# A change to a kernel

A Trainium2 kernel in raw Bass. Each change is traced through the code before it is run; then its result is given, and at the end why.

## The inputs

From the reference program:

~~~python
D_MODEL = 1024
BATCH = 1
SEQ = 1024
DEPTH = 1
N_HEADS_A = 8
N_KV_HEADS_A = 2
HEAD_DIM_A = 64
GROUP_A = N_HEADS_A // N_KV_HEADS_A
N_IDX_HEADS = 4
IDX_DIM = 64
TOPK_MAX = 256
N_HEADS_B = 8
Q_LORA = 384
KV_LORA = 256
NOPE_DIM = 64
ROPE_DIM = 32
V_DIM_B = 64
ROPE_THETA = 10000.0
D_FF = 4 * D_MODEL
PLE_DIM = 256
Q_BLOCK = 128
EPS = 1e-6
IN_SIZES = (
    N_HEADS_A * HEAD_DIM_A,
    N_KV_HEADS_A * HEAD_DIM_A,
    N_KV_HEADS_A * HEAD_DIM_A,
    N_IDX_HEADS * IDX_DIM,
    IDX_DIM,
    N_IDX_HEADS,
    Q_LORA,
    KV_LORA,
    ROPE_DIM,
    D_MODEL,
    D_MODEL,
)
D_IN = sum(IN_SIZES)
kernel_name = "hybrid_dsa_mla_gated_block"
_drawn_inputs = setup_inputs
def setup_inputs(seed: int = 0) -> dict:
    key = jax.random.key(seed)
    ks = jax.random.split(key, 20)
    x = jax.random.normal(ks[0], (BATCH, SEQ, D_MODEL), jnp.float32)
    p = jax.random.normal(ks[1], (DEPTH, BATCH, SEQ, PLE_DIM), jnp.float32)
    offsets = jax.random.randint(ks[2], (BATCH, 1), 0, 4096, dtype=jnp.int32)
    positions = (jnp.arange(SEQ, dtype=jnp.int32)[None, :] + offsets).astype(jnp.int32)
    L = DEPTH
    return {
        "x": x,
        "p": p,
        "positions": positions,
        "g_mix": _gain(ks[3], (L, D_MODEL)),
        "w_in": _dense(ks[4], (L, D_MODEL, D_IN), D_MODEL),
        "g_cq": _gain(ks[5], (L, Q_LORA)),
        "w_uq": _dense(ks[6], (L, Q_LORA, N_HEADS_B * (NOPE_DIM + ROPE_DIM)), Q_LORA),
        "g_ckv": _gain(ks[7], (L, KV_LORA)),
        "w_ukv": _dense(ks[8], (L, KV_LORA, N_HEADS_B * (NOPE_DIM + V_DIM_B)), KV_LORA),
        "w_pa": _dense(ks[9], (L, N_HEADS_A * HEAD_DIM_A, D_MODEL), N_HEADS_A * HEAD_DIM_A),
        "w_pb": _dense(ks[10], (L, N_HEADS_B * V_DIM_B, D_MODEL), N_HEADS_B * V_DIM_B),
        "w_out": _dense(ks[11], (L, D_MODEL, D_MODEL), D_MODEL),
        "g_mlp": _gain(ks[12], (L, D_MODEL)),
        "w_ff1": _dense(ks[13], (L, D_MODEL, D_FF), D_MODEL),
        "w_ff2": _dense(ks[14], (L, D_FF, D_MODEL), D_FF),
        "g_ple": _gain(ks[15], (L, D_MODEL)),
        "w_ple_gate": _dense(ks[16], (L, D_MODEL, D_MODEL), D_MODEL),
        "w_ple": _dense(ks[17], (L, PLE_DIM, D_MODEL), PLE_DIM),
        "g_final": _gain(ks[18], (D_MODEL,)),
    }
def setup_inputs(seed=0):
    import zlib
    import numpy as np
    out = dict(_drawn_inputs(seed))
    spreads = {}
    factors = {'g_cq': 8.0, 'g_ckv': 8.0, 'g_mlp': 3.407, 'g_ple': 8.0, 'g_final': 2.895}
    for name, (base, spread) in spreads.items():
        noise = np.random.default_rng([zlib.crc32(name.encode()), seed]).standard_normal(out[name].shape)
        drawn = base * np.exp(spread * noise) if base else spread * noise
        out[name] = __import__('jax').numpy.asarray(drawn.astype(out[name].dtype))
    for name, factor in factors.items():
        out[name] = (out[name] * factor).astype(out[name].dtype)
    return out
~~~

## The kernel

This version passes the check below. Parts that the changes do not touch are left out, as marked.

~~~python
from contextlib import ExitStack
import concourse.bass as bass
from concourse import mybir
P = 128
F32 = mybir.dt.float32
F32R = mybir.dt.float32r
BF16 = mybir.dt.bfloat16
I32 = mybir.dt.int32
ALU = mybir.AluOpType
ACT = mybir.ActivationFunctionType
AXIS = mybir.AxisListType
HEADS, HEAD_DIM = 8, 64
KV_HEADS_A = 2
IDX_HEADS = 4
TOPK = 256
NOPE, ROPE = 64, 32
THETA = 10000.0
# ... lines 18 to 21 left out
SCALE_B = (NOPE + ROPE) ** -0.5
# ... lines 23 to 27 left out
KT, WCOL = 4, 256
class Place:
# ... lines 30 to 35 stand in the diff
        self.start = (self.slabs, self.groups, self.turns)
    def end(self, trips):
        now = (self.slabs, self.groups, self.turns)
        assert tuple(n - s for n, s in zip(now, self.start)) == self.per, (now, self.start, self.per)
        self.slabs, self.groups, self.turns = (n + p * (trips - 1) for n, p in zip(now, self.per))
# ... lines 41 to 50 stand in the diff
        self.slabs += slabs
        if turn or not slabs:
            self.turns += 1
            done = ("turn", self.value(self.turns, self.per[2]))
        else:
            done = ("slab", self.value(self.slabs, self.per[0]))
        return n % 2, done, self.value(n // 2, per // 2), self.value(n // 2 + 1, per // 2)
def build(nc, x, p, positions, g_mix, w_in, g_cq, w_uq, g_ckv, w_ukv, w_pa, w_pb, w_out, g_mlp, w_ff1, w_ff2,
          g_ple, w_ple_gate, w_ple, g_final, out):
    _, S, D = x.shape
    FF = w_ff1.shape[2]
    QL, KVL, PL = w_uq.shape[1], w_ukv.shape[1], w_ple.shape[1]
    TT = S // P
    DT = D // P
    QT, KVT = QL // P, KVL // P
    HALF = S // 2
    HD = HEADS * HEAD_DIM
# ... lines 68 to 71 left out
    KR0 = CQ0 + QL + KVL
    G0 = KR0 + ROPE
    QB_DIM = NOPE + ROPE
    assert (S, D) == (1024, 1024) and QT == 3 and KVT == 2
    GATES_N = 2 * D // (2 * WCOL)
# ... lines 77 to 79 left out
    KEYS = [(i + 1) * P for i in range(TT)]
    SC_AT = [sum(KEYS[:i]) for i in range(TT)]
    SELECT_FROM = TOPK // P
    x2, p2, out2 = x[0], p[0, 0], out[0]
# ... lines 84 to 90 stand in the diff
        base = (nc.sbuf_base + 31) // 32 * 32
        def at(name, off, shape, dt=F32):
            return nc.alloc_sbuf_tensor_at(name, [P] + shape, dt, offset=base + off)
        W_AT, NX, R1, R2, T = 0, 24 * K, 88 * K, 136 * K, 182 * K
        MISC = 198 * K
        w_raw = [at(f"w_raw{s}", W_AT + s * 4 * K, [KT, WCOL]) for s in range(2)]
# ... lines 97 to 103 stand in the diff
        x_tok = at("x_tok", R1, [TT, D])
# ... lines 105 to 108 left out
        ckv_hi, ckv_lo = at("ckv_hi", R1, [KVT, S], F32R), at("ckv_lo", R1 + 8 * K, [KVT, S], F32R)
# ... lines 110 to 116 stand in the diff
        sc = at("sc", R2, [sum(KEYS)])
# ... lines 118 to 129 left out
        rope_a = at("rope_a", T, [S])
# ... lines 131 to 144 stand in the diff
        pick = at("pick", NX + 59 * K, [HEADS])
# ... lines 146 to 155 left out
        ident = at("ident", m, [P])
        ones = at("ones", m + 512, [P])
# ... lines 158 to 165 stand in the diff
            at0 = names.setdefault(name, (sum(v[1] for v in names.values()), n))[0]
            assert at0 + n <= COLS
            return cols[:, at0:at0 + n]
        g_cq_c, g_ckv_c = col("g_cq", QT), col("g_ckv", KVT)
        g_mlp_c, g_ple_c = col("g_mlp", DT), col("g_ple", DT)
        eps_c = col("eps")
        q_scale = col("q_scale", YT)
        inv_c = col("inv", 2)
# ... lines 174 to 176 left out
        max_c = col("max", 4)
# ... lines 178 to 187 stand in the diff
        rows = at("rows", R1 + 38 * K, [2, P])
        ps = ctx.enter_context(nc.psum_tensor("ps", [P, 8, HALF], F32))
        def bank(b, n=1):
            return ps[:, b:b + n, :].rearrange("p b n -> p (b n)")
        def tile_ps(half, j, n=1):
            return bank(4 * half + 2 * j, 2 * n)
        def sem(name):
            return ctx.enter_context(nc.semaphore(name))
        raw_loaded = [sem("raw_loaded0"), sem("raw_loaded1")]
        hi_ready, lo_ready = sem("hi_ready"), sem("lo_ready")
        slab_used, turn_done = sem("slab_used"), sem("turn_done")
        psum_free = [sem("psum_free0"), sem("psum_free1")]
# ... lines 200 to 205 left out
        ones_again = sem("ones_again")
        row_ready = sem("row_ready")
# ... lines 208 to 214 left out
        inv_copied = sem("inv_copied")
# ... lines 216 to 235 left out
        c_sum = sem("c_sum")
# ... lines 237 to 246 stand in the diff
        turned = sem("turned")
        unit_dve = sem("unit_dve")
        unit_act = sem("unit_act")
# ... lines 250 to 255 stand in the diff
        yb_hi_done = sem("yb_hi_done")
# ... lines 257 to 279 left out
        def complete(eng, done):
            eng.wait_ge(turn_done if done[0] == "turn" else slab_used, done[1])
# ... lines 282 to 296 stand in the diff
        IDX_ORDER = list(range(IDX_HEADS))
        SLOPES = [2.0 ** (-8.0 * (hd + 1) / HEADS) for hd in range(HEADS)]
        LATENTS = [(cq[:, k, :], cq_lo[:, k, :], cq_hi[:, k, :], rms_c[:, 0, :], k == 0, max(k - 1, 0), g_cq_c[:, k:k + 1])
                   for k in range(QT)]
        LATENTS += [(ckv[:, k, :], ckv_lo[:, k, :], ckv_hi[:, k, :], rms_c[:, 1, :], k == 0, QT - 1, g_ckv_c[:, k:k + 1])
# ... lines 302 to 308 stand in the diff
        N = len(STEPS)
        NB = N // 2
        BANK_BLOCKS = HALF // P
        RING = 3
        S_BANK, PV_BANK = 4, 3
        UNITS = []
        UNIT_AT = {}
# ... lines 316 to 322 stand in the diff
            for e in range(2):
# ... lines 324 to 332 left out
        for half in range(2):
# ... lines 334 to 346 left out
        def prob_t_of(n, e):
            return (prob_tb if STEPS[n][0] == "B" else prob_ta)[2 * (n % 2) + e]
# ... lines 349 to 355 stand in the diff
            return 1 + max(n for n, (b, _, q) in enumerate(STEPS) if (b, q) == (br, p))
# ... lines 357 to 359 left out
        def _(sp):
            at_ = Place()
            def load(src, nk=KT, n=WCOL):
                s, first, num, _ = at_.slab()
                if first >= 2:
                    sp.wait_ge(lo_ready, num - 1)
                sp.dma_start(w_raw[s][:, 0:nk, 0:n], src).then_inc(raw_loaded[s], 16)
            def load_kn(w, c0, n=WCOL):
                for k0 in (0, KT):
                    load(wt(w, k0, KT, c0, n), KT, n)
# ... lines 370 to 383 left out
            sp.dma_start(ka[HEAD_DIM:P, 0, :], ka[0:HEAD_DIM, 0, :]).then_inc(ka_copied, 16)
            sp.dma_start(ka[0:HEAD_DIM, 1, :], ka[HEAD_DIM:P, 1, :]).then_inc(ka_copied, 16)
            load_kn(wi, CQ0 + WCOL)
            load_kn(wi, CQ0 + 2 * WCOL, P)
            with sp.Fori(0, GATES_N) as i:
                at_.loop(i, 4, 0)
# ... lines 390 to 433 stand in the diff
                                 gates_d[bass.ds(i * 2 + br * DT, 2)].rearrange("a q n -> q a n")
                                 ).then_inc(sig_loaded, 16)
            sp.wait_ge(gate_saved, 16 * 2 * DT)
            sp.wait_ge(pv_done, NB)
# ... lines 438 to 474 left out
        def _(pool):
# ... lines 476 to 489 left out
            def lo_parts(k):
                for _ in range(k):
                    s, _, num, _ = at_.slab()
                    pool.wait_ge(hi_ready, num + 1)
                    pool.tensor_tensor(w_lo[s][:, :, :], w_raw[s][:, :, :], w_hi[s][:, :, :].bitcast(F32),
                                       ALU.subtract).then_inc(lo_ready, 1)
# ... lines 496 to 524 left out
            def lo_loop(trips, n):
                with pool.Fori(0, trips) as i:
                    at_.loop(i, n, 0)
# ... lines 528 to 540 stand in the diff
        @block.scalar
        def _(act):
            at_ = Place()
            ahead = Place()
            steps = [0]
            def link(ins):
# ... lines 547 to 555 stand in the diff
                    act.activation(w_hi[s][:, :, :], w_raw[s][:, :, :], ACT.Copy).then_inc(hi_ready, 1)
            def group(slabs=0):
                half, done, _, free = at_.group(slabs)
                complete(act, done)
                return half
# ... lines 561 to 564 left out
            for t in range(TT):
# ... lines 566 to 571 left out
                if t == 0:
                    act.wait_ge(row_ready, 1)
                act.activation(rstd_c[:, t % 2:t % 2 + 1], ss_c[:, t % 2:t % 2 + 1], ACT.Sqrt,
                               bias=eps_c, scale=1.0 / D).then_inc(row_std, 1)
                if t >= 1:
# ... lines 577 to 583 stand in the diff
            act.wait_ge(rope_arg, 2)
            link(act.activation(stage[lo:hi, :], stage[lo:hi, :], ACT.Sin, scale=inv_c[lo:hi, 1:2]))
            act.dma_start(rope_d[1], stage[lo:hi, :]).then_inc(rope_saved, 16)
            hi_parts(2)
            half = group(2)
            act.activation(qi[:, :, :].rearrange("q a n -> q (a n)"), bank(4 * half, 4), ACT.Copy).then_inc(
# ... lines 590 to 651 left out
            hi_parts(2)
# ... lines 653 to 659 stand in the diff
                for j in range(2):
                    hi_parts(2)
                    half, done, _, free = at_.group(2)
                    complete(act, done)
                    for t in range(2):
# ... lines 665 to 669 left out
                        else:
                            gate.then_inc(psum_free[half], 1)
                            freed(act, half, free)
                        act.dma_start(gates_d[bass.ds(i * 4 + n, 1)].rearrange("a q n -> q (a n)"),
                                      stage[:, :]).then_inc(gate_saved, 16)
# ... lines 675 to 709 stand in the diff
            def copy_turned(n, e):
# ... lines 711 to 838 left out
        def _(dve):
            at_ = Place()
            steps = [0]
            def link(ins):
                steps[0] += 1
                ins.then_inc(dve_step, 1)
                dve.wait_ge(dve_step, steps[0])
            def group(slabs=0, turn=False):
                half, done, _, free = at_.group(slabs, turn)
                complete(dve, done)
                return half
            dve.memset(eps_c, EPS).then_inc(row_ready, 1)
# ... lines 851 to 859 stand in the diff
            def x_lo(t):
                half, _, _, _ = at_.group()
                dve.wait_ge(n_hi_done, t + 1)
                dve.tensor_tensor(n_lo[:, :, t * P:(t + 1) * P],
                                  bank(4 * half, 2).rearrange("q (k n) -> q k n", k=DT),
# ... lines 865 to 871 stand in the diff
                link(dve.reciprocal(r, r))
                dve.scalar_tensor_tensor(x_tok[:, t, :], x_tok[:, t, :], r, gmix_row[:, :], ALU.mult,
                                         ALU.mult).then_inc(x_scaled, 1)
# ... lines 875 to 882 left out
            def distances(i):
                d = sc[:, SC_AT[i]:SC_AT[i] + KEYS[i]]
                link(dve.tensor_scalar(d, pos_f[:, 0:KEYS[i]], neg_pos[:, i:i + 1], None, ALU.add))
# ... lines 886 to 892 stand in the diff
                link(dve.tensor_scalar(turns, ang, 0.15915494309189535, quarter, ALU.mult, ALU.add))
# ... lines 894 to 896 left out
                link(dve.scalar_tensor_tensor(arg, turns, -TWO_PI_2, arg, ALU.mult, ALU.add))
# ... lines 898 to 906 stand in the diff
            dve.wait_ge(wi_copied, 1)
# ... lines 908 to 939 left out
            for f, i in enumerate(FAR):
# ... lines 941 to 951 left out
# ... lines 952 to 985 stand in the diff
                    if UNITS[u][0] == "dve":
                        k0, k1 = tiles_of(i, half)
                        if n >= 2:
                            dve.wait_ge(pv_done, n - 1)
# ... lines 990 to 1007 left out
            for n in range(N + 1):
                for e in range(2):
# ... lines 1010 to 1020 left out
                    else:
                        if n >= NB + 2:
                            dve.wait_ge(turned, turned_after(n - 2, e))
                        if n == NB and e == 0:
                            dve.wait_ge(near_masked, SELECT_FROM)
                        link(dve.tensor_tensor_reduce(prob_of(n, e)[:, 0:w], s, sc[:, SC_AT[i]:SC_AT[i] + w], 1.0,
                                                      LOWEST, ALU.subtract, ALU.max, top))
                        dve.tensor_scalar(shift, top, -SLOPES[hd], None, ALU.mult).then_inc(shift_ready, 1)
                if n == N:
# ... lines 1030 to 1036 stand in the diff
                                         pick[0:2 * HEADS, :].unsqueeze(2).to_broadcast([2 * HEADS, HEADS, HEAD_DIM])))
# ... lines 1038 to 1151 left out
        def _(pe):
            at_ = Place()
            def group():
                half, _, before, _ = at_.group()
                freed(pe, half, before)
                return half
            def product(half, tiles, slabs, moving, open_=False, first_wait=None, after=None):
                total = sum(nk for nk in slabs)
                k = 0
                for nk in slabs:
                    s, _, num, _ = at_.slab()
                    pe.wait_ge(lo_ready, num + 1)
                    for kk in range(nk):
                        if first_wait:
                            first_wait(k)
                        xh, xl = moving(k)
                        for j, (c, w) in enumerate(tiles):
                            wh, wl = w_hi[s][:, kk, c:c + w], w_lo[s][:, kk, c:c + w]
                            for wm, xm, a, z in ((wh, xh, True, False), (wh, xl, False, False), (wl, xh, False, True)):
                                for t in range(2):
                                    last = pe.matmul(bank(4 * half + 2 * j + t)[0:w, :], wm,
                                                     xm[:, t * HALF:(t + 1) * HALF],
                                                     start=(k == 0 and a), stop=(k == total - 1 and z and not open_))
                        if after:
                            after(k)
                        k += 1
                    last.then_inc(slab_used, 1)
# ... lines 1179 to 1181 left out
            def project(tiles=FULL, wait=None, moving=normed):
                half = group()
                product(half, tiles, (KT, KT), moving, first_wait=wait)
# ... lines 1185 to 1191 stand in the diff
                half = group()
# ... lines 1193 to 1231 left out
                last = pe.transpose(bank(4 * half, 2)[:, t * P:(t + 1) * P], va_features[:, t * P:(t + 1) * P], ident[:, :])
# ... lines 1233 to 1243 stand in the diff
            for c in range(2):
                for t in range(2):
# ... lines 1246 to 1290 stand in the diff
                q = slice(i * P, (i + 1) * P)
                if n == NB:
                    pe.wait_ge(prob_ready, 2 * n)
# ... lines 1294 to 1444 left out
~~~

## The check

Each version is built for the chip and then run in the instruction-level simulator with its race detector on. The run must end, and the outputs must be finite and agree with the reference within bounds. A version can fail by a data race, a semaphore race, a deadlock, NaN or inf, wrong values, a read of memory that it has not written, or a refusal by the build. The simulator fills memory that was never written with NaN and refuses most reads of bytes that still belong to an earlier tile.

## Change 1, to the kernel above

~~~diff
--- before.py
+++ after.py
@@ -30,6 +30,7 @@
     def __init__(self):
         self.slabs = self.groups = self.turns = 0
         self.i, self.per = None, (0, 0, 0)
+        self.more = [0, 0]
     def loop(self, i, slabs=0, groups=0, turns=0):
         assert slabs % 2 == 0 and groups % 2 == 0
         self.i, self.per = i, (slabs, groups, turns)
@@ -41,10 +42,11 @@
         self.i, self.per = None, (0, 0, 0)
     def value(self, first, per):
         return first if self.i is None or per == 0 else self.i * per + first
-    def slab(self):
+    def slab(self, dmas=1):
         n, per = self.slabs, self.per[0]
         self.slabs += 1
-        return n % 2, n, self.value(n, per), self.value(16 * (n // 2 + 1), 8 * per)
+        self.more[n % 2] += dmas - 1
+        return n % 2, n, self.value(n, per), self.value(16 * (n // 2 + 1 + self.more[n % 2]), 8 * per)
     def group(self, slabs=0, turn=False):
         n, per = self.groups, self.per[1]
         self.groups += 1
@@ -84,7 +86,7 @@
     wi, uq, ukv, pa, pb, wo = w_in[0], w_uq[0], w_ukv[0], w_pa[0], w_pb[0], w_out[0]
     f1, f2, pg, pw = w_ff1[0], w_ff2[0], w_ple_gate[0], w_ple[0]
     gates_d = nc.dram_tensor("gates_scratch", (2 * D // P, P, S), F32, kind="Internal").ap()
-    rope_d = nc.dram_tensor("rope_scratch", (2, ROPE, S), F32, kind="Internal").ap()
+    rope_d = nc.dram_tensor("rope_scratch", (2, P, S), F32, kind="Internal").ap()
     ctx = ExitStack()
     with ctx:
         K = 1024
@@ -97,7 +99,9 @@
         w_hi = [at(f"w_hi{s}", W_AT + (8 + s * 4) * K, [KT, WCOL], F32R) for s in range(2)]
         w_lo = [at(f"w_lo{s}", W_AT + (16 + s * 4) * K, [KT, WCOL], F32R) for s in range(2)]
         n_hi, n_lo = at("n_hi", NX, [DT, S], F32R), at("n_lo", NX + 32 * K, [DT, S], F32R)
-        qb, kvb = at("qb", NX, [HEADS, S]), at("kvb", NX + 32 * K, [HEADS, S])
+        qn, kn = at("qn", NX, [HEADS // 2, S]), at("kn", NX + 16 * K, [HEADS // 2, S])
+        qr, qr_other = at("qr", NX + 32 * K, [2, S]), at("qr_other", NX + 40 * K, [2, S])
+        vb = at("vb", NX + 48 * K, [TT, HD])
         merged_hi = at("merged_hi", NX, [DT, S], F32R)
         n2_hi, n2_lo = at("n2_hi", NX + 32 * K, [DT, S], F32R), at("n2_lo", NX, [DT, S], F32R)
         ya_hi, ya_lo = at("ya_hi", NX + 32 * K, [YT, S], F32R), at("ya_lo", NX + 48 * K, [YT, S], F32R)
@@ -110,7 +114,6 @@
         ckv, cq = at("ckv", R1 + 8 * K, [KVT, S]), at("cq", R1 + 28 * K, [QT, S])
         cq_hi, cq_lo = at("cq_hi", R1 + 16 * K, [QT, S], F32R), at("cq_lo", R1 + 28 * K, [QT, S], F32R)
         rms_c = at("rms_c", R1 + 40 * K, [2, S])
-        vb = at("vb", R1, [TT, HD])
         yb_hi, yb_lo = at("yb_hi", R1 + 16 * K, [YT, S], F32R), at("yb_lo", R1 + 32 * K, [YT, S], F32R)
         yb = at("yb", R1 + 32 * K, [YT, S])
         h = at("h", R1, [DT, S])
@@ -131,14 +134,14 @@
         rope_k = at("rope_k", T + 4 * K, [S])
         rope_r = at("rope_r", T + 8 * K, [S])
         rope_cos, rope_sin = at("rope_cos", T + 4 * K, [S]), at("rope_sin", T + 8 * K, [S])
-        swap = [at("swap0", MISC + 4 * K, [S]), at("swap1", R1 + 40 * K, [S])]
-        kr = at("kr", T + 12 * K, [S])
+        rope_t = at("rope_t", T, [S])
+        perm = at("perm", T + 12 * K, [P])
+        kr = at("kr", MISC + 4 * K, [S])
         prob_b = [at(f"prob_b{e}", T + 4 * e * K, [S]) for e in range(2)]
         prob_a = [at(f"prob_a{j}", NX + 4 * j * K, [S]) for j in range(4)]
-        prob_tb = [at(f"prob_tb{j}", off, [S]) for j, off in enumerate((T + 8 * K, T + 12 * K, R1 + 28 * K, MISC + 4 * K))]
+        prob_tb = [at(f"prob_tb{j}", off, [S]) for j, off in enumerate((T + 8 * K, T + 12 * K, R1 + 28 * K, R1))]
         prob_ta = [at(f"prob_ta{j}", NX + (32 + 4 * j) * K, [S]) for j in range(4)]
         ya = at("ya", NX + 16 * K, [YT, S])
-        sums_a = at("sums_a", NX + 58 * K + 768, [TT, HEADS])
         spread = at("spread", NX + 56 * K, [YT, 2, HEAD_DIM], F32R)
         inv_f = at("inv_f", NX + 58 * K, [TT, HEADS])
         inv_hl = at("inv_hl", NX + 58 * K + 256, [TT, 2, HEADS], F32R)
@@ -158,8 +161,8 @@
         ident_b = at("ident_b", m + 1024, [P], BF16)
         causal_b = at("causal_b", m + 1280, [P], BF16)
         small = m + 1536
-        COLS = 64
-        assert base + small + 4 * (COLS + 24) <= nc.sbuf_usable_end
+        COLS = 72
+        assert base + small + 4 * (COLS + 14) <= nc.sbuf_usable_end
         cols = at("cols", small, [COLS])
         names = {}
         def col(name, n=1):
@@ -178,10 +181,11 @@
         shift_c = col("shift", 4)
         neg_pos = col("neg_pos", TT)
         q_norm = col("q_norm", TT)
+        kv_norm = col("kv_norm", TT)
+        count_c = col("count", TT - SELECT_FROM)
         bar_i = at("bar_i", small + 4 * COLS, [TT - TOPK // P], I32)
         bar_f = bar_i.bitcast(F32)
-        count_c = at("count", small + 4 * (COLS + 8), [TT - TOPK // P])
-        drop_i = at("drop", small + 4 * (COLS + 16), [TT - TOPK // P], I32)
+        drop_i = at("drop", small + 4 * (COLS + 8), [TT - TOPK // P], I32)
         w_tok = at("w_tok", R1 + 32 * K, [TT, IDX_HEADS])
         pos_i = at("pos_i", R1 + 33 * K, [S], I32)
         pos_ci = at("pos_ci", R1 + 37 * K, [TT], I32)
@@ -237,10 +241,12 @@
         gate_ready = sem("gate_ready")
         gate_saved = sem("gate_saved")
         table_loaded = sem("table_loaded")
-        swap_loaded = [sem("swap_loaded0"), sem("swap_loaded1")]
         rope_done = sem("rope_done")
-        q_norm_turned = sem("q_norm_turned")
-        kr_copied = sem("kr_copied")
+        qr_in = sem("qr_in")
+        kr_w_loaded = sem("kr_w_loaded")
+        kr_in = sem("kr_in")
+        perm_ready = sem("perm_ready")
+        qr_copied = sem("qr_copied")
         s_ready = sem("s_ready")
         shift_ready = sem("shift_ready")
         prob_ready = sem("prob_ready")
@@ -250,6 +256,7 @@
         pv_done = sem("pv_done")
         y_copied = sem("y_copied")
         norm_ready = sem("norm_ready")
+        kv_inverted = sem("kv_inverted")
         y_norm = sem("y_norm")
         y_hi_done = sem("y_hi_done")
         y_split = sem("y_split")
@@ -282,15 +289,16 @@
         def freed(eng, half, count):
             if not isinstance(count, int) or count > 0:
                 eng.wait_ge(psum_free[half], count)
+        def flat(slab):
+            return slab[:, :, :].rearrange("q k c -> q (k c)")
         def wt(w, k0, nk, c0, n):
             return w[k0 * P:(k0 + nk) * P, :].rearrange("(k q) c -> q k c", q=P)[:, :, bass.ds(c0, n)]
         VA_GROUP = TT + 6
-        SUM_GROUP = VA_GROUP + 3 + 2 * GATES_N
-        KR_GROUP = SUM_GROUP + 1
-        LATENT_HEADS = [(kind, g) for kind in ("q", "kv", "vt") for g in range(HEADS // 2)]
-        KV_GROUP, UQ_GROUP, VT_GROUP = ([KR_GROUP + 1 + LATENT_HEADS.index((kind, g)) for g in range(HEADS // 2)]
-                                        for kind in ("kv", "q", "vt"))
-        OUT_GROUP = KR_GROUP + 1 + len(LATENT_HEADS) + DT
+        SUM_GROUP = VA_GROUP + 3
+        NORM_GROUP = SUM_GROUP + 1
+        KR_GROUP = NORM_GROUP + 1 + 2 * GATES_N
+        LATENT_GROUPS = ["kr", "q_rope", "swap_k", "q_nope", "swap_q", "q_nope", "k_nope", "k_nope", "v", "v"]
+        OUT_GROUP = KR_GROUP + len(LATENT_GROUPS) + DT
         RMS_GROUPS = (OUT_GROUP + 2 * OUT_N, OUT_GROUP + 2 * OUT_N + 2 + 6 * FFN)
         FIN_GROUP = RMS_GROUPS[1] + 1 + 4 * OUT_N
         SQ3 = 2 * OUT_N + 1
@@ -302,7 +310,6 @@
                     for k in range(KVT)]
         def free_count(g):
             return g // 2 + 1
-        ROPES = [kr] + [qb[:, hd, :] for hd in range(HEADS)]
         PAIRS = HEADS // 2
         ORDER = [(TT - 1 - g, g) for g in reversed(range(TT // 2))]
         STEPS = [(br, i, p) for br in "BA" for big, small in ORDER for p in range(PAIRS) for i in (big, small)]
@@ -316,7 +323,7 @@
         def add_unit(engine, *key):
             UNIT_AT[key] = len(UNITS)
             UNITS.append((engine, 1 + sum(1 for u in UNITS if u[0] == engine)))
-        INV_B = NB + 3
+        INV_B = NB + 4
         SPREAD_B = [INV_B + 2 + p for p in range(PAIRS)]
         for n in range(1, N + 1):
             br, i, p = STEPS[n - 1]
@@ -349,7 +356,8 @@
         def wait_copies(engine, u):
             engine.wait_ge(unit_act if UNITS[u][0] == "act" else unit_dve, UNITS[u][1])
         def sums_of(br):
-            return ones[:, 0:TT * HEADS].rearrange("q (t h) -> q t h", t=TT) if br == "B" else sums_a[:, :, :]
+            at0 = TT * HEADS * "BA".index(br)
+            return ones[:, at0:at0 + TT * HEADS].rearrange("q (t h) -> q t h", t=TT)
         def y_of(br):
             return yb if br == "B" else ya
         def y_steps(br, p):
@@ -390,44 +398,44 @@
                 for j in range(2):
                     load_kn(wi, i * (2 * WCOL) + (G0 + j * WCOL))
                 at_.end(GATES_N)
-            load_kn(wi, KR0 - NOPE, QB_DIM)
+            for k0 in range(0, DT, KT):
+                s, _, num, _ = at_.slab()
+                sp.wait_ge(lo_ready, num - 1)
+                for g in range(P // ROPE):
+                    if g == P // ROPE - 1:
+                        sp.wait_ge(kr_w_loaded, 16 * g * (k0 // KT + 1))
+                    sp.dma_start(w_raw[s][:, :, g * ROPE:(g + 1) * ROPE], wt(wi, k0, KT, KR0, ROPE)
+                                 ).then_inc(raw_loaded[s] if g == P // ROPE - 1 else kr_w_loaded, 16)
             sp.wait_ge(rope_saved, 32)
             sp.wait_ge(dist_ready, TT - SELECT_FROM)
-            lo, mid, hi = NOPE, NOPE + ROPE // 2, QB_DIM
-            sp.dma_start(rope_cos[lo:hi, :], rope_d[0]).then_inc(table_loaded, 16)
-            sp.dma_start(rope_sin[lo:hi, :], rope_d[1]).then_inc(table_loaded, 16)
-            def swap_halves(n):
-                if n >= 2:
-                    sp.wait_ge(rope_done, n - 1)
-                b = n % 2
-                sp.dma_start(swap[b][lo:mid, :], ROPES[n][mid:hi, :]).then_inc(swap_loaded[b], 16)
-                sp.dma_start(swap[b][mid:hi, :], ROPES[n][lo:mid, :]).then_inc(swap_loaded[b], 16)
-            def load_kv(g):
-                load(wt(ukv, 0, KVT, g * WCOL, WCOL), KVT)
-            def load_q(g):
-                load(wt(uq, 0, QT, g * 2 * QB_DIM, 2 * QB_DIM), QT, 2 * QB_DIM)
-            load_q(0)
-            load_q(1)
-            freed(sp, KR_GROUP % 2, free_count(KR_GROUP))
-            swap_halves(0)
+            sp.dma_start(rope_cos[:, :], rope_d[0]).then_inc(table_loaded, 16)
+            sp.dma_start(rope_sin[:, :], rope_d[1]).then_inc(table_loaded, 16)
+            s, _, num, _ = at_.slab()
+            sp.wait_ge(lo_ready, num - 1)
+            for k in range(QT):
+                sp.dma_start(w_raw[s][:, k, :].rearrange("q (h c) -> q h c", c=ROPE),
+                             uq[k * P:(k + 1) * P, :].rearrange("q (h c) -> q h c", c=QB_DIM)[:, :, NOPE:QB_DIM]
+                             ).then_inc(raw_loaded[s], 16)
             for g in range(HEADS // 2):
-                if g + 2 < HEADS // 2:
-                    load_q(g + 2)
-                else:
-                    load_kv(g - 2)
-                freed(sp, UQ_GROUP[g] % 2, free_count(UQ_GROUP[g]))
-                swap_halves(2 * g + 1)
-                if g == 3:
-                    load_kv(2)
-                swap_halves(2 * g + 2)
-            load_kv(3)
+                s, _, num, _ = at_.slab()
+                sp.wait_ge(lo_ready, num - 1)
+                for k in range(QT):
+                    sp.dma_start(w_raw[s][:, k, 0:P].rearrange("q (e c) -> q e c", c=NOPE),
+                                 uq[k * P:(k + 1) * P, :].rearrange("q (h c) -> q h c", c=QB_DIM)
+                                 [:, 2 * g:2 * g + 2, 0:NOPE]).then_inc(raw_loaded[s], 16)
+            for k in range(KVT):
+                s, _, num, _ = at_.slab()
+                sp.wait_ge(lo_ready, num - 1)
+                for side in range(2):
+                    sp.dma_start(flat(w_raw[s])[:, side * HD:(side + 1) * HD].rearrange("q (h c) -> q h c", c=NOPE),
+                                 ukv[k * P:(k + 1) * P, :].rearrange("q (h c) -> q h c", c=2 * NOPE)
+                                 [:, :, side * NOPE:(side + 1) * NOPE]).then_inc(raw_loaded[s], 16)
+            sp.wait_ge(rope_done, 3)
+            for u in range(2):
+                sp.dma_start(qr_other[HEAD_DIM:P, u, :], qr[0:HEAD_DIM, u, :]).then_inc(qr_copied, 16)
+                sp.dma_start(qr_other[0:HEAD_DIM, u, :], qr[HEAD_DIM:P, u, :]).then_inc(qr_copied, 16)
             load(wt(pb, 0, KT, 0, WCOL))
             load(wt(pa, 0, KT, 0, WCOL))
-            sp.wait_ge(rope_done, 1)
-            for g in range(HEADS // 2):
-                freed(sp, VT_GROUP[g] % 2, free_count(VT_GROUP[g]))
-                for hd in (2 * g, 2 * g + 1):
-                    sp.dma_start(kvb[lo:hi, hd, :], kr[lo:hi, :]).then_inc(kr_copied, 16)
             def load_gates(i):
                 for br in range(2):
                     sp.dma_start(sig_ab[:, br, :, :],
@@ -528,13 +536,13 @@
                     lo_parts(n)
                     at_.end(trips)
             lo_loop(GATES_N, 4)
-            lo_parts(HEADS + 2)
-            pool.wait_ge(norm_ready, 1)
-            pool.memset(ones[:, 0:TT * HEADS], 1.0).then_inc(ones_again, 1)
+            lo_parts(HEADS + 1)
             for k in range(YT):
                 pool.wait_ge(yb_hi_done, k + 1)
                 pool.tensor_tensor(yb_lo[:, k, :], yb[:, k, :], yb_hi[:, k, :].bitcast(F32),
                                    ALU.subtract).then_inc(yb_split, 1)
+            pool.wait_ge(norm_ready, 2)
+            pool.memset(ones[:, :], 1.0).then_inc(ones_again, 1)
             lo_parts(DT - 2)
             for trips, n in ((OUT_N, 4), (FFN, 8), (OUT_N, 6)):
                 lo_loop(trips, n)
@@ -547,9 +555,9 @@
                 steps[0] += 1
                 ins.then_inc(act_step, 1)
                 act.wait_ge(act_step, steps[0])
-            def hi_parts(k):
+            def hi_parts(k, dmas=1):
                 for _ in range(k):
-                    s, first, num, filled = ahead.slab()
+                    s, first, num, filled = ahead.slab(dmas)
                     act.wait_ge(raw_loaded[s], filled)
                     if first >= 2:
                         act.wait_ge(slab_used, num - 1)
@@ -577,7 +585,7 @@
                     x_hi(t - 1)
             hi_parts(2)
             x_hi(TT - 1)
-            lo, hi = NOPE, QB_DIM
+            lo, hi = 0, P
             act.wait_ge(rope_arg, 1)
             link(act.activation(rope_r[lo:hi, :], rope_r[lo:hi, :], ACT.Sin))
             act.dma_start(rope_d[0], rope_r[lo:hi, :]).then_inc(rope_saved, 16)
@@ -653,7 +661,13 @@
             half = group(2)
             latent(4, tile_ps(half, 0), half)
             latent_hi(4, half)
-            act.wait_ge(c_sum, 3)
+            half = group()
+            act.activation(rms_c[:, 0, :], tile_ps(half, 0), ACT.Sqrt, bias=eps_c, scale=1.0 / QL)
+            act.activation(rms_c[:, 1, :], tile_ps(half, 1), ACT.Sqrt, bias=eps_c, scale=1.0 / KVL).then_inc(
+                psum_free[half], 1)
+            half = group()
+            act.activation(q_norm, tile_ps(half, 0)[:, 0:TT], ACT.Copy, scale=1.0 / SCALE_B)
+            act.activation(kv_norm, tile_ps(half, 0)[:, TT:2 * TT], ACT.Copy).then_inc(psum_free[half], 1)
             with act.Fori(0, GATES_N) as i:
                 at_.loop(i, 4, 2)
                 ahead.loop(i, 4)
@@ -675,35 +689,32 @@
                         act.wait_ge(gate_saved, i * 64 + 16 * (n + 1))
                 at_.end(GATES_N)
                 ahead.end(GATES_N)
-            half = group()
-            act.activation(rms_c[:, 0, :], tile_ps(half, 0), ACT.Sqrt, bias=eps_c, scale=1.0 / QL)
-            act.activation(rms_c[:, 1, :], tile_ps(half, 1), ACT.Sqrt, bias=eps_c, scale=1.0 / KVL).then_inc(
-                psum_free[half], 1)
+            hi_parts(1, QT)
+            half = group(2)
+            act.activation(kr[:, :], tile_ps(half, 0), ACT.Copy).then_inc(kr_in, 1)
+            act.wait_ge(kr_in, 1)
+            act.sem_inc(psum_free[half], 1)
+            hi_parts(2, QT)
+            half = group(1)
+            act.activation(qr[:, :, :].rearrange("q u n -> q (u n)"), bank(4 * half, 4), ACT.Copy).then_inc(qr_in, 1)
+            act.wait_ge(qr_in, 1)
+            act.sem_inc(psum_free[half], 1)
+            at_.group()
+            for g in range(2):
+                hi_parts(2, QT if g == 0 else 2)
+                half = group(2)
+                act.activation(qn[:, 2 * g:2 * g + 2, :].rearrange("q u n -> q (u n)"), bank(4 * half, 4),
+                               ACT.Copy).then_inc(psum_free[half], 1)
+                at_.group()
+            at_.group()
+            act.wait_ge(kv_inverted, 1)
+            for g in range(2):
+                half = group(2 * g)
+                for j in range(4):
+                    t = 4 * g + j
+                    last = act.activation(vb[:, t, :], bank(4 * half + j), ACT.Copy, scale=kv_norm[:, t:t + 1])
+                last.then_inc(psum_free[half], 1)
             hi_parts(2)
-            half = group(2)
-            act.activation(kr[lo:hi, :], tile_ps(half, 0)[lo:hi, :], ACT.Copy)
-            act.wait_ge(q_norm_turned, 1)
-            act.activation(q_norm, tile_ps(half, 1)[:, 0:TT], ACT.Copy,
-                           scale=1.0 / SCALE_B).then_inc(psum_free[half], 1)
-            def values(g):
-                half = group()
-                for j in range(2):
-                    hd = 2 * g + j
-                    last = act.activation(vb[:, :, hd * HEAD_DIM:(hd + 1) * HEAD_DIM],
-                                          bank(4 * half + j).rearrange("q (t n) -> q t n", t=TT), ACT.Copy)
-                last.then_inc(psum_free[half], 1)
-            for kind, g in LATENT_HEADS:
-                if kind == "vt":
-                    values(g)
-                    continue
-                hi_parts(1)
-                if kind == "kv":
-                    at_.group(1)
-                    continue
-                half = group(1)
-                for j in range(2):
-                    last = act.activation(qb[0:QB_DIM, 2 * g + j, :], tile_ps(half, j)[0:QB_DIM, :], ACT.Copy)
-                last.then_inc(psum_free[half], 1)
             def copy_unit(u, dst, src):
                 act.wait_ge(turned, u + 1)
                 act.activation(dst, src, ACT.Copy).then_inc(unit_act, 1)
@@ -851,9 +862,10 @@
             link(dve.memset(rows[0:1, :, :], 0.0))
             half_rope = ROPE // 2
             for j in range(half_rope):
-                dve.memset(rows[0:1, 0, NOPE + j:NOPE + j + half_rope + 1:half_rope], THETA ** (-j / half_rope))
-            dve.memset(rows[0:1, 1, NOPE:NOPE + half_rope], -1.0)
-            dve.memset(rows[0:1, 1, NOPE + half_rope:QB_DIM], 1.0).then_inc(row_ready, 1)
+                dve.memset(rows[0:1, 0, j:P:half_rope], THETA ** (-j / half_rope))
+            signs = rows[0:1, 1, :].rearrange("q (g h j) -> q g h j", h=2, j=half_rope)
+            dve.memset(signs[:, :, 0, :], -1.0)
+            dve.memset(signs[:, :, 1, :], 1.0).then_inc(row_ready, 1)
             for t in range(YT):
                 for j in range(2):
                     dve.memset(q_scale[j * HEAD_DIM:(j + 1) * HEAD_DIM, t:t + 1], SCALE_A / SLOPES[2 * t + j])
@@ -865,7 +877,7 @@
                                   n_hi[:, :, t * P:(t + 1) * P].bitcast(F32), ALU.subtract).then_inc(psum_free[half], 1)
             dve.wait_ge(gains_loaded, 16)
             dve.wait_ge(col_done, 1)
-            dve.tensor_copy(inv_c[0:QB_DIM, :], bank(2)[0:QB_DIM, 0:2]).then_inc(inv_copied, 1)
+            dve.tensor_copy(inv_c, bank(2)[:, 0:2]).then_inc(inv_copied, 1)
             for t in range(TT):
                 dve.wait_ge(row_std, t + 1)
                 r = rstd_c[:, t % 2:t % 2 + 1]
@@ -886,7 +898,7 @@
                 return dve.scalar_tensor_tensor(d, d, -1.0, d, ALU.mult, ALU.max)
             for i in range(SELECT_FROM):
                 distances(i).then_inc(near_dist, 1)
-            lo, hi = NOPE, QB_DIM
+            lo, hi = 0, P
             ang, turns = rope_a[lo:hi, :], rope_k[lo:hi, :]
             link(dve.tensor_scalar(ang, pos_f[lo:hi, :], inv_c[lo:hi, 0:1], None, ALU.mult))
             for arg, quarter in ((rope_r[lo:hi, :], 0.25), (stage[lo:hi, :], 0.0)):
@@ -898,9 +910,9 @@
                 link(dve.scalar_tensor_tensor(arg, turns, -TWO_PI_3, arg, ALU.mult, ALU.add))
                 link(dve.tensor_scalar(arg, arg, quarter * 2 * 3.141592653589793, PI, ALU.add, ALU.min))
                 dve.tensor_scalar(arg, arg, -PI, None, ALU.max).then_inc(rope_arg, 1)
-            for slabs in [2] * 6 + [0] + [2] * (2 + 2 * GATES_N) + [0] + [2]:
+            for slabs in [2] * 6 + [0] + [2] * 2 + [0] * 2 + [2] * (2 * GATES_N):
                 at_.group(slabs)
-            assert at_.groups == KR_GROUP + 1
+            assert at_.groups == KR_GROUP
             dve.wait_ge(wi_done, 1)
             dve.tensor_scalar(w_tok[:, :, :].rearrange("q t h -> q (t h)"), bank(7)[:, 0:TT * IDX_HEADS],
                               (IDX_HEADS * HEAD_DIM) ** -0.5, None, ALU.mult).then_inc(wi_copied, 1)
@@ -952,34 +964,44 @@
                 link(dve.tensor_scalar(s_i, pos_f[:, 0:e], neg_pos[:, i:i + 1], None, ALU.add))
                 link(dve.scalar_tensor_tensor(s_i, s_i, -1.0, s_i, ALU.mult, ALU.max))
                 dve.scalar_tensor_tensor(s_i, work, -NEG, s_i, ALU.mult, ALU.max).then_inc(dist_ready, 1)
-            freed(dve, SUM_GROUP % 2, free_count(SUM_GROUP))
+            freed(dve, NORM_GROUP % 2, free_count(NORM_GROUP))
             link(dve.reciprocal(rms_c[:, 1, :], rms_c[:, 1, :]))
-            def rope(n):
-                rows_, sw = ROPES[n][lo:hi, :], swap[n % 2][lo:hi, :]
-                dve.wait_ge(swap_loaded[n % 2], 32 * (n // 2 + 1))
-                link(dve.tensor_tensor(sw, sw, rope_sin[lo:hi, :], ALU.mult))
-                link(dve.tensor_tensor(rows_, rows_, rope_cos[lo:hi, :], ALU.mult))
-                dve.tensor_tensor(rows_, rows_, sw, ALU.add).then_inc(rope_done, 1)
-            for kind, g in LATENT_HEADS:
-                if kind == "q":
-                    half, _, _, free = at_.group(1)
-                    if g == 0:
-                        freed(dve, KR_GROUP % 2, free_count(KR_GROUP))
-                        link(dve.reciprocal(q_norm, q_norm))
-                        dve.wait_ge(table_loaded, 32)
-                        rope(0)
-                    if g < HEADS // 2 - 1:
-                        rope(2 * g + 1)
-                        rope(2 * g + 2)
-                elif kind == "kv":
-                    half = group(1)
-                    for j in range(2):
-                        last = dve.tensor_tensor(kvb[:, 2 * g + j, :], tile_ps(half, j), rms_c[:, 1, :], ALU.mult)
-                    last.then_inc(psum_free[half], 1)
-                    if g < 2:
-                        rope(HEADS - 1 + g)
+            link(dve.reciprocal(kv_norm, kv_norm))
+            dve.sem_inc(kv_inverted, 1)
+            link(dve.reciprocal(q_norm, q_norm))
+            dve.wait_ge(gate_saved, 16 * 2 * DT)
+            halves = [m[:, :].rearrange("q (g h j) -> q g h j", h=2, j=half_rope) for m in (perm, ident)]
+            for side in range(2):
+                dve.tensor_copy(halves[0][:, :, side, :], halves[1][:, :, 1 - side, :]).then_inc(perm_ready, 1)
+            def rope(n, half, j):
+                x = kr[:, :] if n == 0 else qr[:, n - 1, :]
+                if n:
+                    dve.wait_ge(rope_done, n)
+                ins = dve.tensor_tensor(rope_t[:, :], tile_ps(half, j), rope_sin[:, :], ALU.mult)
+                if n != 1:
+                    link(ins)
+                    dve.sem_inc(psum_free[half], 1)
                 else:
-                    at_.group()
+                    link(ins)
+                link(dve.tensor_tensor(x, x, rope_cos[:, :], ALU.mult))
+                dve.tensor_tensor(x, x, rope_t[:, :], ALU.add).then_inc(rope_done, 1)
+            dve.wait_ge(table_loaded, 32)
+            at_.group(2)
+            at_.group(1)
+            half = group()
+            rope(0, half, 0)
+            at_.group(2)
+            half = group()
+            rope(1, half, 0)
+            rope(2, half, 1)
+            at_.group(2)
+            for g in range(2):
+                half = group()
+                for j in range(2):
+                    last = dve.tensor_tensor(kn[:, 2 * g + j, :], tile_ps(half, j), rms_c[:, 1, :], ALU.mult)
+                last.then_inc(psum_free[half], 1)
+            at_.group()
+            at_.group(2)
             def copy_turned(n):
                 i = STEPS[n][1]
                 for e, half, u in turn_units(n):
@@ -1030,7 +1052,8 @@
                     invert_sums("A")
                 if n >= 1:
                     copy_turned(n - 1)
-                if n == NB + 1:
+                if n == NB + 2:
+                    dve.wait_ge(pv_done, NB)
                     link(dve.tensor_tensor(pick[0:2 * HEADS, :], ident[0:2 * HEADS, 0:HEADS],
                                            ident[0:2 * HEADS, HEADS:2 * HEADS], ALU.add))
                     link(dve.tensor_copy(spread[0:2 * HEADS, :, :, :].rearrange("q p e d -> q (p e) d"),
@@ -1185,7 +1208,7 @@
             pe.wait_ge(consts_ready, 4)
             pe.wait_ge(row_ready, 2)
             for c in range(2):
-                last = pe.matmul(bank(2)[0:QB_DIM, c:c + 1], rows[0:1, c, 0:QB_DIM], ones[0:1, 0:1],
+                last = pe.matmul(bank(2)[:, c:c + 1], rows[0:1, c, :], ones[0:1, 0:1],
                                  start=True, stop=True)
             last.then_inc(col_done, 1)
             for t in range(TT):
@@ -1233,11 +1256,6 @@
             last.then_inc(turn_done, 1)
             project()
             project(((0, P),))
-            with pe.Fori(0, GATES_N) as i:
-                at_.loop(i, 4, 2, 2)
-                project()
-                project()
-                at_.end(GATES_N)
             half = group()
             pe.wait_ge(c_sum, 3)
             pe.wait_ge(c_sq, QT + KVT)
@@ -1246,45 +1264,114 @@
                     last = pe.matmul(bank(4 * half + 2 * c + t), ones[:, :], rms_c[:, c, t * HALF:(t + 1) * HALF],
                                      start=True, stop=True)
             last.then_inc(turn_done, 1)
-            project(((0, QB_DIM),))
+            half = group()
             freed(pe, SUM_GROUP % 2, free_count(SUM_GROUP))
-            for t in range(TT):
-                last = pe.matmul(tile_ps((at_.groups - 1) % 2, 1)[:, t:t + 1], rms_c[0:1, 0, t * P:(t + 1) * P],
-                                 ones[0:1, 0:1], start=True, stop=True)
-            last.then_inc(q_norm_turned, 1)
+            for c in range(2):
+                for t in range(TT):
+                    last = pe.matmul(tile_ps(half, 0)[:, c * TT + t:c * TT + t + 1],
+                                     rms_c[0:1, c, t * P:(t + 1) * P], ones[0:1, 0:1], start=True, stop=True)
+            last.then_inc(turn_done, 1)
+            with pe.Fori(0, GATES_N) as i:
+                at_.loop(i, 4, 2, 2)
+                project()
+                project()
+                at_.end(GATES_N)
+            def three(outs, sides, first, last):
+                (wh, wl), xs2 = sides
+                for w, x, a, z in ((wh, 0, True, False), (wh, 1, False, False), (wl, 0, False, True)):
+                    for t, o in enumerate(outs):
+                        ins = pe.matmul(o, w, xs2[x][:, t * HALF:(t + 1) * HALF], start=first and a, stop=last and z)
+                return ins
+            def both(s):
+                return flat(w_hi[s]), flat(w_lo[s])
+            def swap_rows(half, j, x):
+                for t in range(2):
+                    last = pe.matmul(bank(4 * half + 2 * j + t), perm[:, :], x[:, t * HALF:(t + 1) * HALF],
+                                     start=True, stop=True)
+                return last
+            half = group()
+            for k0 in range(2):
+                s, _, num, _ = at_.slab()
+                pe.wait_ge(lo_ready, num + 1)
+                for kk in range(KT):
+                    k = k0 * KT + kk
+                    last = three([bank(4 * half + t) for t in range(2)],
+                                 ((w_hi[s][:, kk, 0:P], w_lo[s][:, kk, 0:P]), normed(k)), k == 0, k == DT - 1)
+                last.then_inc(slab_used, 1)
+            half = group()
             pe.wait_ge(c_lo, QT + KVT)
-            for kind, g in LATENT_HEADS:
+            product(half, FULL, (QT,), lambda k: (cq_hi[:, k, :], cq_lo[:, k, :]))
+            half = group()
+            pe.wait_ge(perm_ready, 2)
+            pe.wait_ge(kr_in, 1)
+            swap_rows(half, 0, kr).then_inc(turn_done, 1)
+            def q_nope():
                 half = group()
-                if kind == "kv":
-                    product(half, FULL, (KVT,), lambda k: (ckv_hi[:, k, :], ckv_lo[:, k, :]))
-                elif kind == "q":
-                    product(half, ((0, QB_DIM), (QB_DIM, QB_DIM)), (QT,),
-                            lambda k: (cq_hi[:, k, :], cq_lo[:, k, :]))
-                else:
-                    freed(pe, KV_GROUP[g] % 2, free_count(KV_GROUP[g]))
-                    for j in range(2):
-                        for t in range(TT):
-                            last = pe.transpose(bank(4 * half + j)[:, t * HEAD_DIM:(t + 1) * HEAD_DIM],
-                                                kvb[HEAD_DIM:P, 2 * g + j, t * P:(t + 1) * P],
-                                                ident[HEAD_DIM:P, HEAD_DIM:P])
+                for j in range(2):
+                    s, _, num, _ = at_.slab()
+                    pe.wait_ge(lo_ready, num + 1)
+                    for k in range(QT):
+                        last = three([bank(4 * half + 2 * j + t) for t in range(2)],
+                                     ((w_hi[s][:, k, 0:P], w_lo[s][:, k, 0:P]), (cq_hi[:, k, :], cq_lo[:, k, :])), k == 0, k == QT - 1)
+                    last.then_inc(slab_used, 1)
+            q_nope()
+            half = group()
+            pe.wait_ge(qr_in, 1)
+            for u in range(2):
+                last = swap_rows(half, u, qr[:, u, :])
+            last.then_inc(turn_done, 1)
+            q_nope()
+            kv_slabs = [at_.slab() for _ in range(KVT)]
+            for _, _, num, _ in kv_slabs:
+                pe.wait_ge(lo_ready, num + 1)
+            for g in range(2):
+                half = group()
+                for j in range(2):
+                    for k in range(KVT):
+                        pair = [w[:, (2 * g + j) * P:(2 * g + j + 1) * P] for w in both(kv_slabs[k][0])]
+                        last = three([bank(4 * half + 2 * j + t) for t in range(2)],
+                                     (pair, (ckv_hi[:, k, :], ckv_lo[:, k, :])), k == 0, k == KVT - 1)
+                last.then_inc(turn_done, 1)
+            for g in range(2):
+                half = group()
+                for k in range(KVT):
+                    wh, wl = [w[:, HD:2 * HD] for w in both(kv_slabs[k][0])]
+                    for j in range(4):
+                        tok = slice((4 * g + j) * P, (4 * g + j + 1) * P)
+                        xh, xl = ckv_hi[:, k, tok], ckv_lo[:, k, tok]
+                        for x, w, a, z in ((xh, wh, True, False), (xh, wl, False, False), (xl, wh, False, True)):
+                            last = pe.matmul(bank(4 * half + j), x, w, start=k == 0 and a, stop=k == KVT - 1 and z)
+                    if g == 1:
+                        last.then_inc(slab_used, 1)
+                if g == 0:
                     last.then_inc(turn_done, 1)
             for half in range(2):
                 freed(pe, half, (at_.groups + 1 - half) // 2)
-            pe.wait_ge(kr_copied, 16 * HEADS)
-            pe.wait_ge(rope_done, HEADS + 1)
+            pe.wait_ge(qr_copied, 64)
+            pe.wait_ge(rope_done, 3)
             pe.wait_ge(ka_copied, 32)
             def scores_b(n):
                 _, i, p = STEPS[n]
                 q = slice(i * P, (i + 1) * P)
+                w0 = min(HALF, KEYS[i])
+                chunks = [(c, min(HALF, KEYS[i] - c)) for c in range(0, KEYS[i], HALF)]
+                own, other = (qr, qr_other) if p % 2 == 0 else (qr_other, qr)
+                for c, w in chunks:
+                    for e in range(2):
+                        if c == 0 and n >= 1:
+                            pe.wait_ge(prob_ready, 2 * (n - 1) + e + 1)
+                        r = slice(e * HEAD_DIM, (e + 1) * HEAD_DIM)
+                        pe.matmul(bank(S_BANK + 2 * e + c // HALF)[:, 0:w], qn[r, p, q], kn[r, p, c:c + w],
+                                  start=True, stop=False)
+                pieces = chunks if len(chunks) == 2 else [(0, w0 // 2), (w0 // 2, w0 - w0 // 2)]
                 for e in range(2):
-                    hd, b = 2 * p + e, S_BANK + 2 * e
-                    if n >= 1:
-                        pe.wait_ge(prob_ready, 2 * (n - 1) + e + 1)
-                    for c in range(0, KEYS[i], HALF):
-                        w = min(HALF, KEYS[i] - c)
-                        pe.matmul(bank(b + c // HALF)[:, 0:w], qb[0:QB_DIM, hd, q], kvb[0:QB_DIM, hd, c:c + w],
-                                  start=True, stop=c + w < KEYS[i])
-                    pe.matmul(bank(b, 2)[:, i * P:(i + 1) * P], ident_b[:, :], causal_b[:, :],
+                    for lower, (c, w) in enumerate(pieces):
+                        r = slice(lower * HEAD_DIM + e * ROPE, lower * HEAD_DIM + (e + 1) * ROPE)
+                        pe.matmul(bank(S_BANK + 2 * e + c // HALF)[:, c % HALF:c % HALF + w],
+                                  (other if lower else own)[r, p // 2, q], kr[r, c:c + w],
+                                  start=False, stop=c + w <= i * P)
+                for e in range(2):
+                    pe.matmul(bank(S_BANK + 2 * e, 2)[:, i * P:(i + 1) * P], ident_b[:, :], causal_b[:, :],
                               start=False, stop=True).then_inc(s_ready, 1)
             def scores_a(n):
                 _, i, p = STEPS[n]
~~~

### Trace

1. Hunks in order.
- `Place.more` and `slab(dmas)` count extra DMAs on `raw_loaded`.
- `rope_d` grows to 128 rows.
- `qb`, `kvb` give way to `qn`, `kn`, `qr`, `qr_other`, and `vb` moves to NX+48K.
- `kr` moves to MISC+4K, `perm` to T+12K, `rope_t` to T, `prob_tb[3]` to R1. `sums_a` moves into `ones`.
- `COLS` becomes 72, with `kv_norm` and `count` in it.
- Semaphores `qr_in`, `kr_in`, `kr_w_loaded`, `perm_ready`, `qr_copied`, `kv_inverted` are new.
- The SUM and NORM groups move ahead of the gates; ten latent groups follow.
- SP, Pool, ACT, DVE and PE sequences are rewritten; `INV_B` and the `pick` step move later.

2. Group numbers. VA_GROUP is 14, SUM 17, NORM 18, gates 19 to 26 (`GATES_N` = 4), KR 27. DVE counts 8 from `x_lo`, then 6+1+2+2+8, giving 27, which meets its assertion. The latents are kr 27, q_rope 28, swap_k 29, q_nope 30, swap_q 31, q_nope 32, k_nope 33 and 34, v 35 and 36. ACT's and DVE's calls, skips included, both follow that list. PE's final `freed` has `at_.groups` = 37: half 0 needs 19 and half 1 needs 18, matching the even and odd groups.

3. Turn and slab completions. swap_k, swap_q, both k_nope groups and v0 raise `turn_done`. ACT's `group(2 * g)` with g=0 is a turn, and PE raises it under `if g == 0`. For v1 PE raises `slab_used` once per k, two in all, and ACT and DVE count 2 slabs. These agree.

4. Slab counts. After kr come q_rope, four q_nope, two kv: 7, where 8 stood. ACT issues `hi_parts` 1+2+2+2+2 = 9, reaching pb and pa since it runs two ahead; the old total was 10. Pool's `HEADS + 1` drops by the same one. pb now starts on the other parity, which `n % 2` carries through everywhere; the two-slab loops preserve it.

5. Does `raw_loaded` add up? A kr slab sends three DMAs to `kr_w_loaded`, and SP waits 48 then 96 before the fourth, on `raw_loaded`: 16, so dmas=1. A q slab adds 48 and a kv slab 32, and `hi_parts(…, QT)` and `(2, 2)` match. `more` is added before the target is formed, so each wait is for the full sum. The Trainium skill's page on DMA says only the full count means all data landed; no partial value is used.

6. Could the rotation lock? Number the slabs qr 0, q 1–4, kv 5–6. ACT converts slab 0 and frees kr. Slab 2 needs slab 0 used: PE's group 28 only needs 26 free. Slabs 3 and 4 need q0 and q1 used: group 30 needs 28, which ACT freed already. Slabs 5 and 6 need q2 and q3: group 32 needs 30, also freed. DVE frees 29 and 31, having waited on gates, tables and PE, none of them on a later slab. SP's `rope_done` 3 wait comes after all kv loads, so it starves nobody. It drains.

7. The sum groups before the gates need `c_sum` and `c_sq`; their producers are left out. PE now waits for them earlier. ACT formerly waited `c_sum` 3 there too; that wait is replaced by SUM's turn, which comes after PE's `c_sum` wait. `freed(dve, NORM_GROUP…)` asks psum_free[0] ≥ 10, the tenth even group, so PE has read `rms_c` before DVE inverts it.

8. `kr` at MISC+4K: is it written while the selection still runs? ACT's `hi_parts(1, QT)` precedes the copy and needs a slab SP loads only after `dist_ready` 6. `swap[0]` and `prob_tb[3]`, which had those bytes before, began after the same wait. `perm` is written after `gate_saved` reaches 256, which is 16 gate stores of 16.

9. The NX overlays. `qr`, `qn`, `kn` and `vb` cover `n_hi`/`n_lo`. ACT writes `qr` after q_rope's `slab_used`, and PE's reads for the kr product come earlier in its ordered matmul stream. `vb` covers `spread`, `inv_f` and `pick`; DVE now has `dve.wait_ge(pv_done, NB)` before `pick`. `prob_ta` covers `qr` and `qr_other` exactly, 32K to 48K, and belongs to branch A, after the B scores. `prob_tb[3]` at R1 covers `ckv_hi`, last read by v1 before any score.

10. Rope arithmetic. Frequencies repeat every 16 rows, signs are -1 then +1 per 32, and `perm` swaps 16-row halves and is symmetric. `rope_t` holds swapped times sin; then x·cos + rope_t. That is the same rotation. `rope(1)` and `rope(2)` wait on the previous `rope_done` before overwriting `rope_t`, and swap_q is freed only after the second read.

11. Head selection. Head 2p+e sits in `qr[:, p//2]` at row 64(p%2)+32e. For p even, piece 0 reads `qr` at 32e and piece 1 reads `qr_other` at 64+32e, the copy of row 32e. For p odd the two buffers exchange. `kr` is repeated four times, so all four start rows 0/32/64/96 hold the same key. The four copies give `qr_copied` 64.

12. Norms. `kv_norm` has tokens on partitions, inverted before `kv_inverted`, and scales v in ACT; `kn` takes the inverted `rms_c`; q takes `q_norm`. `vb[:, t, hd*64…]` keeps its layout.

13. PSUM in `scores_b`. Each bank starts with the nope product over the chunk's full width, `start=True`; rope and mask add. For i=2 the pieces are 0–191 and 192–383, with stop false on the second while the mask covers only 256–383. Ordering to the reader is by `s_ready`, not by stop.

14. For i<4 both pieces write one bank, from row tiles at 0 and 64 (or 32 and 96), back to back. Is that a bank collision? The Trainium skill's PSUM page says that different row tiles must not access one bank at the same time and leaves it to software. The columns are disjoint and the queue is in order, but matmuls of different row groups can overlap. This is a real concern for silicon; whether the simulator raises it between two PE instructions is not shown.

15. `ones` now holds both branches' sums, 64 columns each. Pool's memset waits `norm_ready` 2, after the yb split; the pb and pa slabs PE needs first are already split by `lo_parts(9)`. The lines that raise `norm_ready` are left out.

16. Columns: visible names reach 66 of 72, with three lines left out, so the sum cannot be closed. `drop` ends at COLS+14, matching the bound.

17. Counts, overlays and mathematics close. The riskiest new access is the shared bank in step 14; for ordinary ordering it is `vb` under `spread`, closed by `dve.wait_ge(pv_done, NB)`. The forecast is a pass, with a bank conflict as the main alternative.

Verdict before the run: it passes the check (chance of passing: 72 in 100).

### Result

The version failed with a data race.

~~~text
PsumBankConflict: PSUM bank conflict (core 0): PE WRITE(ps) and the earlier PE WRITE(ps) both use PSUM bank 4, partitions 0-31, and nothing orders them: the earlier instruction is PE instruction #1853 and engine PE is only synchronized with PE instructions through #1850. PSUM collision: two Tensor Engine matmuls from different row tiles (stationary operands at SBUF partitions 0 and 64, tiling mode 32x128) write the same PSUM bank quadrant (partitions 0-127 and 0-127) without ordering. The PE array runs different row tiles of one tiling mode concurrently; on trn2 this is NRT error 1004 (PSUM_COLLISION) at 4 or more fp32 columns per matmul and silently wrong sums at 1-2 columns.
Prior Instruction I-5636 :  PE Matmult out=[dt.float32@ps_set+2048:[[4096, 128], [1, 256]]] in=[dt.float32@kr_107_set:[[1024, 32], [1, 256]], dt.float32@qr_59_set+384:[[2048, 32], [1, 128]]] start_tensor_calc=False stop_tensor_calc=True tile_size=(32, 128) tile_position=(0, 0) 
Current Instruction I-5637 :  PE Matmult out=[dt.float32@ps_set+2304:[[4096, 128], [1, 256]]] in=[dt.float32@kr_107_set+65792:[[1024, 32], [1, 256]], dt.float32@qr_other_60_set+131456:[[2048, 32], [1, 128]]] start_tensor_calc=False stop_tensor_calc=False tile_size=(32, 128) tile_position=(64, 0) 
~~~

## Trying a fix

Step 14 found it. The refused pair is the two rope `pieces` of i=3, e=0: `kr` columns 0-255 from the row tile at 0, then 256-511 from 64, both into bank 4. One chunk needs one piece per head, so each rope bank gets one row tile.

~~~diff
--- before.py
+++ after.py
@@ -1354,5 +1354,4 @@
                 _, i, p = STEPS[n]
                 q = slice(i * P, (i + 1) * P)
-                w0 = min(HALF, KEYS[i])
                 chunks = [(c, min(HALF, KEYS[i] - c)) for c in range(0, KEYS[i], HALF)]
                 own, other = (qr, qr_other) if p % 2 == 0 else (qr_other, qr)
@@ -1364,7 +1363,6 @@
                         pe.matmul(bank(S_BANK + 2 * e + c // HALF)[:, 0:w], qn[r, p, q], kn[r, p, c:c + w],
                                   start=True, stop=False)
-                pieces = chunks if len(chunks) == 2 else [(0, w0 // 2), (w0 // 2, w0 - w0 // 2)]
                 for e in range(2):
-                    for lower, (c, w) in enumerate(pieces):
+                    for lower, (c, w) in enumerate(chunks):
                         r = slice(lower * HEAD_DIM + e * ROPE, lower * HEAD_DIM + (e + 1) * ROPE)
                         pe.matmul(bank(S_BANK + 2 * e + c // HALF)[:, c % HALF:c % HALF + w],
~~~

With i<4, head e=0 writes bank 4 from row tile 0 and e=1 writes bank 6 from 32; with i>=4 the four rope matmuls keep banks 4 to 7. Columns, sums and semaphore counts stay the same. The nope products use 64-row tiles, another mode, and i=4, which runs first, already passed that sequence. The remaining risk is a later fault in left-out lines, such as the overlays or `norm_ready`, which this stop hid. Chance of passing: 77 in 100.

The patched version passed the check.

The run confirms that one rope matmul per chunk clears the conflict and that no other fault showed behind it; the patched version was not run on a chip. The patch cures the fault: with i<4 a bank receives rope from one row tile. It gives up the split of a single chunk over two row tiles per head, so `qr_other` serves even p, and `qr` odd p, only where there are two chunks.

## Why change 1 failed

The deciding rule is in the message, and the Trainium skill's PSUM page agrees: different row tiles may not access one bank at the same time, and software must order them. Disjoint columns do not help. That page measured error 1004 at 4 or more columns, so a chip would be harmed too. The kernel before the change contracted `qb[0:QB_DIM, hd, q]`, 96 rows from partition 0, so these scores had no second row tile.

The trace in hindsight. Step 14 reached the pair, the row starts and the rule, then set it aside: "whether the simulator raises it between two PE instructions is not shown." The check runs with the race detector on and fails a version by a data race. The PSUM page gives two TensorE writes from different row tiles of one tiling mode into one bank and quadrant as raising `PSUM_COLLISION`, and its rule is to guard by bank and quadrant, not by address. That and `for lower, (c, w) in enumerate(pieces)` with both pieces in one bank sufficed before the run.

Step 17 then listed the conflict as only "the main alternative", although it is issued on every pass with i<4 and no wait stands between the two matmuls. The `vb` access it ranked beside it had a closing line, while step 14 had none.

The recounted sums hold: 27 groups, `psum_free[0]` at 10, 66 visible columns, and the i=2 pieces (0, 192) and (192, 192).

To carry over. When a change gives matmuls of less than the full array height operands at different SBUF start partitions, such as 0 and 64, list the PSUM bank each row tile writes. Two row tiles of one tiling mode in one bank quadrant need ordering even at disjoint columns, and their shared PE queue does not supply it.
